# A change to a kernel

A Trainium2 kernel in Tile. Each change is traced through the code before it is run; then its result is given, and at the end why.

## The inputs

From the reference program:

~~~python
D_MODEL = 1024
BATCH = 1
SEQ = 1024
DEPTH = 2
CTX_LEN = 256
GRID_W = 64
BLOCK = 128
WINDOW = 128
ROPE_BASE = 10000.0
EPS = 1e-6
NEG_INF = -1e30
H_A = 8
HKV_A = 2
G_A = H_A // HKV_A
HD_A = 64
SCALE_A = HD_A ** -0.5
H_B = 8
Q_LORA = 384
KV_LORA = 256
NOPE_B = 64
ROPE_B = 32
V_B = 64
SCALE_B = (NOPE_B + ROPE_B) ** -0.5
W_C = 512
CONV_K = 3
W_BRANCH = 512
IN_SIZES = (H_A * HD_A, HKV_A * HD_A, HKV_A * HD_A, W_BRANCH,
            Q_LORA, KV_LORA, ROPE_B, W_BRANCH,
            W_C, W_C, W_C, W_BRANCH,
            D_MODEL, D_MODEL, D_MODEL)
D_IN = sum(IN_SIZES)
kernel_name = "hybrid_gated_branch_diffusion_trunk"
_drawn_inputs = setup_inputs
def setup_inputs(seed: int = 0) -> dict:
    key = jax.random.key(seed)
    ks = jax.random.split(key, 17)
    f32 = jnp.float32
    def nrm(k, shape, scale):
        return jax.random.normal(k, shape, f32) * scale
    return {
        "x": nrm(ks[0], (BATCH, SEQ, D_MODEL), 1.0),
        "c": nrm(ks[1], (BATCH, D_MODEL), 1.0),
        "ctx": nrm(ks[2], (BATCH, CTX_LEN, D_MODEL), 1.0),
        "c_ctx": nrm(ks[3], (D_MODEL,), 1.0),
        "w_mod": nrm(ks[4], (DEPTH, D_MODEL, 3 * D_MODEL), 0.5 * D_MODEL ** -0.5),
        "b_mod": nrm(ks[5], (DEPTH, 3 * D_MODEL), 0.01),
        "g_pre": 1.0 + nrm(ks[6], (DEPTH, D_MODEL), 0.05),
        "g_post": 1.0 + nrm(ks[7], (DEPTH, D_MODEL), 0.05),
        "w_in": nrm(ks[8], (DEPTH, D_MODEL, D_IN), D_MODEL ** -0.5),
        "sink": nrm(ks[9], (DEPTH, H_A), 1.0),
        "g_qa": 1.0 + nrm(ks[10], (DEPTH, Q_LORA), 0.05),
        "w_qb": nrm(ks[11], (DEPTH, Q_LORA, H_B * (NOPE_B + ROPE_B)), Q_LORA ** -0.5),
        "g_kva": 1.0 + nrm(ks[12], (DEPTH, KV_LORA), 0.05),
        "w_kvb": nrm(ks[13], (DEPTH, KV_LORA, H_B * (NOPE_B + V_B)), KV_LORA ** -0.5),
        "conv_w": nrm(ks[14], (DEPTH, CONV_K, W_C), CONV_K ** -0.5),
        "w_branch": nrm(ks[15], (DEPTH, 3, W_BRANCH, D_MODEL), W_BRANCH ** -0.5),
        "w_o": nrm(ks[16], (DEPTH, D_MODEL, D_MODEL), D_MODEL ** -0.5),
    }
def setup_inputs(seed=0):
    import zlib
    import numpy as np
    out = dict(_drawn_inputs(seed))
    spreads = {}
    factors = {'b_mod': 3.01, 'g_post': 2.71, 'sink': 8.0, 'g_qa': 8.0, 'g_kva': 8.0}
    for name, (base, spread) in spreads.items():
        noise = np.random.default_rng([zlib.crc32(name.encode()), seed]).standard_normal(out[name].shape)
        drawn = base * np.exp(spread * noise) if base else spread * noise
        out[name] = jnp.asarray(drawn.astype(out[name].dtype))
    for name, factor in factors.items():
        out[name] = (out[name] * factor).astype(out[name].dtype)
    return out
~~~

## The kernel

This version passes the check below. Parts that the changes do not touch are left out, as marked.

~~~python
from contextlib import ExitStack
from itertools import zip_longest
import numpy as np
import concourse.bass as bass
import concourse.tile as tile
from concourse import mybir
from concourse._compat import with_exitstack
F32 = mybir.dt.float32
F32R = mybir.dt.float32r
BF16 = mybir.dt.bfloat16
AF = mybir.ActivationFunctionType
ALU = mybir.AluOpType
# ... lines 13 to 15 left out
P = 128
D = 1024
KT = D // P
SEQ = 1024
CTX = 256
T = SEQ + CTX
NX = SEQ // P
NT = T // P
DEPTH = 2
# ... lines 25 to 28 left out
H = 8
HD = 64
# ... lines 31 to 37 left out
O_QA, O_KA, O_VA, O_ZA = 0, 512, 640, 768
O_QL, O_KVL, O_KR, O_ZB = 1280, 1664, 1920, 1952
O_BC, O_CC, O_UC, O_ZC = 2464, 2976, 3488, 4000
O_GA, O_GB, O_GC = 4512, 5536, 6560
CH = [(0, 512), (512, 512), (1024, 256)]
# ... lines 43 to 46 left out
PT_BUFS = 3
KP0, KP1, VP0, QP0 = -16.0, 2.0, 2.0, -5.0
F_BUFS = 5
W_COLS = 288
class _Trunk:
# ... lines 52 to 57 left out
        self.cst = ctx.enter_context(tc.tile_pool(name="cst", bufs=1, side="left"))
        self.dr = ctx.enter_context(tc.tile_pool(name="dr", bufs=1, space=DRAM))
    def nm(self, s):
        self.n += 1
        return f"{s}_{self.n}"
    def pool(self, es, name, side="left"):
        return es.enter_context(
            self.tc.tile_pool(name=self.nm(name), bufs=1, side=side, reuse_waits="tile")
        )
    def psum(self, banks):
# ... lines 68 to 70 left out
        self.tb = banks
        self.ps = self.pses.enter_context(
            self.tc.tile_pool(name=self.nm("ps"), bufs=1, space=PSUM, reuse_waits="tile")
        )
    def bank(self):
        return self.ps.tile([P, 512], F32, tag="T", name=self.nm("T"), bufs=self.tb)
# ... lines 77 to 82 left out
    def dram(self, shape, dt, name):
        return self.dr.tile(shape, dt, tag=self.nm(name), name=self.nm(name))
    def hi_act(self, hi, src):
        self.nc.scalar.activation(hi, src, AF.Copy)
    def hi_pool(self, hi, src):
        self.nc.gpsimd.tensor_scalar(hi, src, 1.0, 1.0, op0=ALU.mult, op1=ALU.mult)
    def lo_dve(self, lo, src, hi):
        self.nc.vector.tensor_tensor(lo, src, hi.bitcast(F32), ALU.subtract)
    def mm3(self, out, lh, ll, rh, rl, start, stop):
        mm = self.nc.tensor.matmul
        mm(out, lhsT=lh, rhs=rh, start=start, stop=False)
        mm(out, lhsT=lh, rhs=rl, start=False, stop=False)
        mm(out, lhsT=ll, rhs=rh, start=False, stop=stop)
# ... lines 96 to 99 left out
    def setup(self):
        nc, a, cst = self.nc, self.a, self.cst
# ... lines 102 to 105 left out
        es = ExitStack()
# ... lines 107 to 116 left out
        pt = self.bank()
        nc.tensor.transpose(pt[:, :66], rows, self.ident[:66, :66])
        cols = cst.tile([P, 66], F32, name="cols")
# ... lines 120 to 127 left out
        sg = tmp.tile([P, 16], F32, name="sg")
# ... lines 129 to 135 left out
        self.sh = [cst.tile([P, KT, 2], F32, name=f"sh{l}") for l in range(DEPTH)]
        self.gate = [self.dram([2, D], F32, f"gate{l}") for l in range(DEPTH)]
        es.close()
    def tables(self):
        nc, a, cst = self.nc, self.a, self.cst
        es = ExitStack()
# ... lines 142 to 160 left out
        for r in (0, 32, 64):
            part = tmp.tile([P, DEPTH * H], BF16, name=self.nm("part"))
# ... lines 163 to 166 left out
    def mod_steps(self, l, cols, pool, bank, bufs):
        nc, a = self.nc, self.a
        n = 256
        def load(c0):
            raw = pool.tile([P, KT, n], F32, tag="wm", name=self.nm("wm"), bufs=bufs)
            nc.sync.dma_start(raw, a["w_mod"][l, :, c0 : c0 + n].rearrange("(k p) f -> p k f", p=P))
            bm = pool.tile([2, n], F32, tag="bm", name=self.nm("bm"), bufs=bufs)
            nc.sync.dma_start(bm, a["b_mod"][l : l + 1, c0 : c0 + n].to_broadcast([2, n]))
            return raw, bm
        def chunk(c0, got):
            raw, bm = got()
            pt = bank()
            for k in range(KT):
                nc.tensor.matmul(
                    pt[0:2, :n], lhsT=self.sc[:, k, :], rhs=raw[:, k, :], start=(k == 0), stop=(k == KT - 1)
                )
            row = pool.tile([2, n], F32, tag="mrow", name=self.nm("mrow"), bufs=2)
            nc.vector.tensor_tensor(row, pt[0:2, :n], bm, ALU.add)
            def rest():
                if c0 >= 2 * D:
                    nc.sync.dma_start(self.gate[l][:, c0 - 2 * D : c0 - 2 * D + n], row)
                else:
                    self.mod_cols(l, c0, n // P, row, bank())
            return rest
        steps = []
        for c0 in cols:
            got = self.lazy(lambda c0=c0: load(c0))
            steps.append((3.5, got, lambda c0=c0, got=got: chunk(c0, got)))
        return steps
    def mod_cols(self, l, c0, nk, row, pc):
# ... lines 197 to 200 left out
        k0 = (c0 % D) // P
# ... lines 202 to 213 left out
    def w_halves(self):
        hi = self.w.tile([P, KT, W_COLS], F32R, tag="wh", name=self.nm("wh"), bufs=2)
        lo = self.w.tile([P, KT, W_COLS], F32R, tag="wl", name=self.nm("wl"), bufs=2)
        return hi, lo
    def w_tiles(self):
        raw = self.w.tile([P, KT, W_COLS], F32, tag="raw", name=self.nm("raw"), bufs=1)
        return raw, *self.w_halves()
    def split_w(self, raw, hi, lo, kt, n):
        half = n // 2
        for c0 in (0, half):
            s = slice(c0, c0 + half)
            self.hi_act(hi[:, :kt, s], raw[:, :kt, s])
            self.lo_dve(lo[:, :kt, s], raw[:, :kt, s], hi[:, :kt, s])
        return hi, lo
    def load_w(self, src, kt, n):
        nc = self.nc
        raw, hi, lo = self.w_tiles()
        col = 0
        for s in src:
            w = s.shape[1]
            nc.sync.dma_start(raw[:, :kt, col : col + w], s.rearrange("(k p) f -> p k f", p=P))
            col += w
        assert col == n
        return self.split_w(raw, hi, lo, kt, n)
    def proj(self, wh, wl, c0, xh, xl, kt, n, bank=None):
        pt = (bank or self.bank)()
        for k in range(kt):
            self.mm3(
                pt[:, :n],
                wh[:, k, c0 : c0 + P],
                wl[:, k, c0 : c0 + P],
                xh(k),
                xl(k),
                k == 0,
                k == kt - 1,
            )
        return pt[:, :n]
    def proj_h(self, wh, wl, c0, c):
        n = CH[c][1]
        hH, hL = self.h[c]
        return self.proj(wh, wl, c0, lambda k: hH[:, k, :n], lambda k: hL[:, k, :n], KT, n)
    def win(self, c0, n):
        return self.a["w_in"][self.l, :, c0 : c0 + n]
    def alloc_hm(self, es):
        self.hm = self.pool(es, "hm", side="right")
    def hm_tiles(self, c):
        n = CH[c][1]
        return [self.hm.tile([P, KT, n], F32R, tag=f"hm{c}{j}", name=self.nm("hm")) for j in "HL"]
    def xn_tile(self, pool, bufs):
        return pool.tile([P, D], F32, tag="xn", name=self.nm("xn"), bufs=bufs)
    def h_norm(self, pool, x, xn, junk):
        nc = self.nc
        ss = pool.tile([P, 2], F32, tag="hss", name=self.nm("hss"), bufs=4)
        nc.scalar.activation(junk, x, AF.Square, accum_out=ss[:, 0:1])
        self.rstd(ss[:, 1:2], ss[:, 0:1], D)
        def rest():
            nc.vector.tensor_scalar(xn, x, ss[:, 1:2], None, op0=ALU.mult)
# ... lines 271 to 286 stand in the diff
                AF.Identity,
# ... lines 288 to 295 stand in the diff
            return self.load_w([self.a["w_branch"][self.l, i, :, g * 256 : g * 256 + 256]], 4, 256)
        for g in range(4):
            w = self.lazy(lambda g=g: load(g))
            for c in self.chunks:
                for s in range(2):
                    m = 2 * g + s
                    got = self.lazy(lambda m=m, c=c: pre(m, c))
                    def block(w=w, s=s, c=c):
                        o, n = CH[c]
                        wh, wl = w()
                        return self.proj(
                            wh, wl, s * P, lambda k: yH[:, k, o : o + n], lambda k: yL[:, k, o : o + n], 4, n
                        )
                    steps.append(
                        (
                            12 * CH[c][1] / 2400.0,
                            lambda w=w, got=got: (w(), got()),
                            lambda m=m, c=c, got=got, block=block: use(m, c, got(), block),
# ... lines 314 to 415 stand in the diff
        wh, wl = self.load_w(src, KT, n)
        for t in tiles:
            hH, hL = self.h[min(t // 4, 2)]
            o = (t % 4) * P
            pt = self.bank()
            for k in range(KT):
                self.mm3(
                    pt[:, :n],
                    hH[:, k, o : o + P],
                    hL[:, k, o : o + P],
                    wh[:, k, :n],
                    wl[:, k, :n],
                    k == 0,
                    k == KT - 1,
                )
            use(t, pt)
    def rope(self, pool, dsts, src, tab, t, nh, half):
        nc = self.nc
        if t >= NX:
            for dst in dsts:
                nc.scalar.activation(dst, src, AF.Copy)
            return
        w = nh * 2 * half
        u = pool.tile([P, 256], F32, tag="ru", name=self.nm("ru"), bufs=2)
        v = pool.tile([P, 256], F32, tag="rv", name=self.nm("rv"), bufs=2)
        u4 = u[:, :w].rearrange("p (h s f) -> p h s f", s=2, f=half)
        v4 = v[:, :w].rearrange("p (h s f) -> p h s f", s=2, f=half)
        uf = u[:, :w].rearrange("p (g f) -> p g f", f=half)
        vf = v[:, :w].rearrange("p (g f) -> p g f", f=half)
        sf = src.rearrange("p h s f -> p (h s) f")
        for i, d in ((0, uf), (1, vf)):
            nc.vector.tensor_tensor(
                d, sf, tab[:, i, t, :].unsqueeze(1).to_broadcast([P, 2 * nh, half]), ALU.mult
            )
        for dst in dsts:
            nc.gpsimd.tensor_tensor(dst[:, :, 0, :], u4[:, :, 0, :], v4[:, :, 1, :], ALU.subtract)
            nc.gpsimd.tensor_tensor(dst[:, :, 1, :], u4[:, :, 1, :], v4[:, :, 0, :], ALU.add)
    def token_major(self, lp, qp):
        nc = self.nc
        es = ExitStack()
        tp = self.pool(es, "tm")
        qt = range(self.nq)
        self.qA = qp.tile([P, self.nq, 512], F32, name=self.nm("qA"))
        self.kA = qp.tile([P, NT, 2, 2, HD], F32, name=self.nm("kA"))
        self.qlat = lp.tile([P, self.nq, QL], F32, name=self.nm("qlat"))
# ... lines 461 to 493 left out
        def use_q(i):
            def use(t, pt):
                q = self.qA[:, t, i * 256 : i * 256 + 256]
                self.rope(tp, [v4(q, 32)], v4(pt[:, :256], 32), self.ropeA, t, 4, 32)
                q_part(t, pt[:, 256:288], 320 + 32 * i, 32, 3 + i)
                if i == 1:
                    nc.vector.reduce_sum(ssq[:, t, 5:6], ssq[:, t, 1:5], axis=AX.X)
                    norm(self.qlat[:, t, :], t, 1, ssq[:, t, 5:6], QL)
# ... lines 502 to 510 left out
    def a_prepare(self, kp, tp):
# ... lines 512 to 515 left out
        for j in range(2):
            kh = kp.tile([P, T], F32R, name=self.nm("kh"))
            kl = kp.tile([P, T], F32R, name=self.nm("kl"))
            for o, n in CH:
                pt = self.bank()
                for i in range(n // P):
                    src = self.kA[:, o // P + i, j].rearrange("p d f -> p (d f)")
# ... lines 523 to 528 left out
        def step(h, c):
            o, n = CH[c]
            pt = self.bank()
            for i in range(n // P):
                src = self.qA[:, o // P + i, h * HD : h * HD + 2 * HD]
# ... lines 534 to 540 left out
    def lat_T(self, pool, src, kt, ntile, name):
        hi = pool.tile([P, kt, ntile * P], F32R, name=self.nm(name + "H"))
        lo = pool.tile([P, kt, ntile * P], F32R, name=self.nm(name + "L"))
# ... lines 544 to 552 left out
        return hi, lo, [(lambda t0=t0, k=k: step(t0, k)) for t0 in range(0, ntile, 4) for k in range(kt)]
    def b_keys(self, kp, others):
        nc, l, a = self.nc, self.l, self.a
        others = list(others)
        def other():
            if others:
                others.pop(0)()
        raw, hi, lo = self.w_tiles()
# ... lines 561 to 563 left out
        wh, wl = (flat(t).rearrange("p (k e h d) -> p k e h d", k=2, e=2, h=H) for t in (hi, lo))
# ... lines 565 to 572 left out
        wh, wl = (flat(t).rearrange("p (k e f) -> p e k f", k=2, e=2) for t in (hi, lo))
# ... lines 574 to 584 left out
        kvH, kvL, steps = self.lat_T(kp, self.kvlat, 2, NT, "kvT")
        for fn in steps:
# ... lines 587 to 640 left out
        def load(h, c):
            o, n = CH[c]
            tb = pool.tile([P, 512], F32, tag="tab", name=self.nm("tab"), bufs=bufs)
            nc.sync.dma_start(tb[:, :n], self.a["k_rope_t"][h % 2][:, o : o + n])
            return tb
        def block(h, c, got):
            o, n = CH[c]
            wh, wl = (w[:, :, h % 4] for w in ws[h // 4]())
            pt = self.proj(wh, wl, 0, lambda k: qH[:, k, o : o + n], lambda k: qL[:, k, o : o + n], 3, n, bank)
            q = pool.tile([P, 512], F32, tag="qo", name=self.nm("qo"), bufs=4)
            nc.vector.tensor_tensor(q[:, :n], pt, got()[:, :n], ALU.mult)
            nc.sync.dma_start(self.qs[h][:, o : o + n], q[:, :n])
        steps = []
# ... lines 654 to 663 left out
        def put(v, fn):
            items.append((v, len(items), fn))
        x = 0.0
        y = 0.0
        first = sum(b[0] + b[2] for b in units[0]["banks"])
        begin, ends = [], []
# ... lines 670 to 697 left out
        total = sum(c for c, _, _ in fill)
        x, at, rest = 0.0, -first - lead - 1.0, []
        for cost, pre, fn in fill:
# ... lines 701 to 706 left out
        for _, _, fn in sorted(items, key=lambda i: (round(i[0], 6), i[1])):
# ... lines 708 to 713 left out
        got = self.lazy(make)
# ... lines 715 to 776 left out
        c0, n = t0 * P, (t1 - t0) * P
        r0 = (h % 2) * 64
        other = 64 - r0
# ... lines 780 to 796 left out
    def lazy(self, make):
        box = []
        def get():
            if not box:
                box.append(make())
            return box[0]
        return get
    def attn_a(self, lp, tp, out, fill):
        nc, l = self.nc, self.l
        mm = nc.tensor.matmul
# ... lines 807 to 813 left out
            def load(h=h):
                q1 = lp.tile([P, T], F32R, tag="q1", name=self.nm("q1"), bufs=2)
                nc.sync.dma_start(q1[:, : self.tq].bitcast(F32), self.qas[h][:, : self.tq])
                return q1
# ... lines 818 to 895 left out
    def attn_b(self, tp, out, fill):
        nc = self.nc
        mm = nc.tensor.matmul
# ... lines 899 to 902 left out
        def halves(hi, lo, f):
            self.hi_act(hi, f)
            self.lo_dve(lo, f, hi)
        for h in range(H):
# ... lines 907 to 928 left out
            def score(t, t0, q, k_=k_):
# ... lines 930 to 943 left out
                steps = []
# ... lines 945 to 961 left out
                cols = (0, T) if t < NX else (SEQ, T)
                return p, (steps, *self.soft_fns(tp, parts, p, [5, 8] if t < NX else [2], cols))
            for t0, t1 in self.units():
# ... lines 965 to 976 left out
                for i, kt in enumerate(kts):
                    blocks = lambda kt=kt, pts=pts: [p(kt * P, (kt + 1) * P) for p in pts.values()]
# ... lines 979 to 991 left out
    def alloc_gated(self, es, name):
        yp = self.pool(es, name)
        yH = yp.tile([P, 4, self.tq], F32R, name=self.nm("yH"))
        yL = yp.tile([P, 4, self.tq], F32R, name=self.nm("yL"))
        return yH, yL
    def merge(self, which, yH, yL, tp, bufs, acc, put):
        nc = self.nc
        late = []
        def pre(m, c):
            o, n = CH[c]
            g = tp.tile([P, 512], F32, tag="f", name=self.nm("g"), bufs=bufs)
            a = tp.tile([P, 512], F32, tag="f", name=self.nm("a"), bufs=bufs)
            nc.sync.dma_start(g[:, :n], self.sg[which][m][:, o : o + n])
            nc.sync.dma_start(a[:, :n], acc[m][:, o : o + n])
            return g, a
        def use(m, c, loaded, block):
            n = CH[c][1]
            g, a = loaded
            ins = nc.vector.tensor_tensor(g[:, :n], block(), g[:, :n], ALU.mult)
            nc.gpsimd.tensor_tensor(a[:, :n], a[:, :n], g[:, :n], ALU.add)
            for fn in late:
                with self.tc.issue_after(ins.ins):
                    fn()
            late[:] = [lambda: put(m, c, a[:, :n])]
            if which == 0 or (m, c) == (KT - 1, self.chunks[-1]):
                late.pop()()
        return self.branch(which, yH, yL, pre, use)
    def out_gains(self, pool):
# ... lines 1020 to 1022 left out
        G = []
        for i in range(2 if self.nq == NT else 1):
            g = pool.tile([P, D], F32, name=self.nm("G"))
# ... lines 1026 to 1029 left out
    def out_proj(self, m_tiles, G, first, xin, done, begin, follow):
        nc, l, a = self.nc, self.l, self.a
        es = ExitStack()
        tp = self.pool(es, "op")
# ... lines 1034 to 1054 left out
        def ahead(at):
            ci, gi = divmod(at + 1, 4)
            if ci < len(self.chunks):
                weights(order[ci][gi])
            else:
                follow()
        for ci, c in enumerate(self.chunks):
            ts = range(CH[c][0] // P, (CH[c][0] + CH[c][1]) // P)
            rows = {}
            mH, mL = m_tiles[c]
            for gi, g in enumerate(order[ci]):
                wh, wl = weights(g)
                for t in ts:
                    if gi == 0:
                        rows[t] = (
                            tp.tile([P, D], F32, tag="orw", name=self.nm("orw"), bufs=6),
# ... lines 1071 to 1073 left out
                    o = (t * P) - CH[c][0]
                    pt = self.bank()
                    for k in range(KT):
                        self.mm3(
                            pt[:, :256],
                            mH[:, k, o : o + P],
                            mL[:, k, o : o + P],
                            wh[:, k, :256],
                            wl[:, k, :256],
                            k == 0,
                            k == KT - 1,
                        )
                    j = tp.tile([P, 256], F32, tag="junk", name=self.nm("junk"), bufs=1)
                    nc.scalar.activation(j, pt[:, :256], AF.Square, accum_out=ss[:, g : g + 1])
                    s = slice(g * 256, g * 256 + 256)
                    ins = nc.vector.tensor_tensor(
                        w[:, s], pt[:, :256], G[1 if t >= NX else 0][:, s], ALU.mult
                    )
                    if t == ts[0]:
                        ahead(4 * ci + gi)
                    if gi == 3:
                        nc.vector.reduce_sum(ss[:, 4:5], ss[:, 0:4], axis=AX.X)
                        self.rstd(ss[:, 5:6], ss[:, 4:5], D)
                        xo = tp.tile([P, D], F32, tag="xo", name=self.nm("xo"), bufs=2 if begin else 4)
                        nc.sync.dma_start(xo, xin(t))
                    with self.tc.issue_after(ins.ins):
# ... lines 1100 to 1140 stand in the diff
        xns[0]()
        rest = None
        for i, (_, _, fn) in enumerate(steps):
            for _, load, _ in steps[i : i + 3]:
                load()
            if i == 2:
# ... lines 1147 to 1164 stand in the diff
            self.nq = NX if last else NT
            self.tq = self.nq * P
            self.chunks = [0, 1] if last else [0, 1, 2]
            self.macc = [self.dram([P, T], F32, "macc") for _ in range(KT)]
# ... lines 1169 to 1182 stand in the diff
            qp = self.pool(eq, "qp")
            self.token_major(lp, qp)
            ehm.close()
            ek = ExitStack()
            kp = self.pool(ek, "ka", side="right")
            et = ExitStack()
            qH, qL, lsteps = self.lat_T(self.pool(et, "qt", side="right"), self.qlat, 3, self.nq, "qT")
            ep = ExitStack()
            steps = self.a_prepare(kp, self.pool(ep, "apr", side="right"))
            ws = self.q_weights()
            steps = steps[:2] + [ws[0]] + [s for p in zip_longest(steps[2:], lsteps) for s in p if s]
            self.b_keys(self.pool(ep, "kp", side="right"), steps)
            ws[1]()
            ep.close()
            eq.close()
            if not last:
                qp = self.pool(el, "qp")
                steps = self.b_queries(qp, ws, qH, qL, self.bank, 6)
                for i, (_, _, fn) in enumerate(steps):
                    for _, load, _ in steps[i : i + 6]:
                        load()
                    fn()
                et.close()
            el.close()
            self.psum(2)
            ey = ExitStack()
            yH, yL = self.alloc_gated(ey, "ya")
            ep = ExitStack()
            tp = self.pool(ep, "aa", side="right")
            lp = self.pool(ep, "al", side="right")
            if last:
                fill = self.b_queries(lp, ws, qH, qL, self.cbank, 2)
            else:
                fill = self.mod_steps(l, range(2 * D, 3 * D, 256), lp, self.cbank, 2)
                fill += self.mod_steps(l + 1, range(0, 3 * D, 256), lp, self.cbank, 2)
            self.attn_a(lp, tp, (yH, yL), fill)
            ep.close()
            if last:
                et.close()
            ek.close()
            eb = ExitStack()
            tp = self.pool(eb, "ab", side="right")
            def put(m, c, t):
                o, n = CH[c]
                nc.sync.dma_start(self.macc2[m][:, o : o + n], t)
            fill = self.merge(0, yH, yL, tp, F_BUFS, self.macc, put)
            self.attn_b(tp, (yH, yL), fill)
            eb.close()
            self.psum(8)
            ehm = ExitStack()
            self.alloc_hm(ehm)
            m_tiles = {c: self.hm_tiles(c) for c in self.chunks}
            ehp = ExitStack()
            G = self.out_gains(self.pool(ehp, "g", side="right"))
            def put(m, c, t):
                mH, mL = m_tiles[c]
                self.hi_act(mH[:, m, :], t)
                self.lo_dve(mL[:, m, :], t, mH[:, m, :])
            eb = ExitStack()
            steps = self.merge(1, yH, yL, self.pool(eb, "bb"), 10, self.macc2, put)
            first = self.lazy(lambda: self.load_w([a["w_o"][l, :, :256]], KT, 256))
            for i, (_, _, fn) in enumerate(steps):
                for _, load, _ in steps[i : i + 4]:
                    load()
                fn()
                if i == 3 * len(steps) // 4:
                    first()
            eb.close()
            ey.close()
            if last:
                def done(t, w):
                    nc.sync.dma_start(a["out"][0, t * P : (t + 1) * P, :], w)
# ... lines 1255 to 1260 stand in the diff
                    if t < NX:
                        nc.sync.dma_start(x1[t], w)
                    xn = self.xn_tile(hp, 6)
                    xns[min(t // 4, 2)].append(xn)
# ... lines 1265 to 1276 stand in the diff
    rows = SEQ // GRID_W
    row = np.repeat(np.arange(rows, dtype=f), GRID_W)
    col = np.tile(np.arange(GRID_W, dtype=f), rows)
    def tab(rot):
        ax = rot // 2
        inv = (f(ROPE_BASE) ** (-np.arange(0, ax, 2, dtype=f) / f(ax))).astype(f)
        ang = np.concatenate([row[:, None] * inv, col[:, None] * inv], axis=-1).astype(f)
        ang = ang.astype(np.float64)
        return np.stack([np.cos(ang), np.sin(ang)]).astype(f)
    ra, rb = tab(HD), tab(RB)
    cos, sin = rb[0].T, rb[1].T
    rt = np.zeros((64, T), f)
    rt[0:16, :SEQ] = cos
    rt[16:32, :SEQ] = cos
    rt[32:48, :SEQ] = -sin
    rt[48:64, :SEQ] = sin
    rt[0:32, SEQ:] = 1.0
    one = np.ones((64, T), f)
    rope_t = np.stack([np.concatenate([one, rt]), np.concatenate([rt, one])]) * f(SCALE_B)
    q = np.arange(P)[:, None]
# ... lines 1297 to 1306 left out
def tile_hybrid_trunk(ctx: ExitStack, tc: tile.TileContext, aps):
    _Trunk(ctx, tc, aps).run()
_INS = ["x", "c", "ctx", "c_ctx", "w_mod", "b_mod", "g_pre", "g_post", "w_in", "sink",
        "g_qa", "w_qb", "g_kva", "w_kvb", "conv_w", "w_branch", "w_o"]
def kernel(**inputs):
# ... lines 1312 to 1317 left out
    for name, arr in every.items():
        arrays[f"in_{name}_dram"] = arr
        aps[name] = nc.dram_tensor(
            f"in_{name}_dram", arr.shape, mybir.dt.from_np(arr.dtype), kind="ExternalInput"
# ... lines 1322 to 1327 left out
~~~

## The check

Each version is built for the chip and then run in the instruction-level simulator with its race detector on. The run must end, and the outputs must be finite and agree with the reference within bounds. A version can fail by a data race, a semaphore race, a deadlock, NaN or inf, wrong values, a read of memory that it has not written, or a refusal by the build. The simulator fills memory that was never written with NaN and refuses most reads of bytes that still belong to an earlier tile. Tile gives a tile its slot at its first write; tiles of one tag take their slots in the order in which the code first writes them, while other ready work may be reordered; a deadlock over slots is found when the kernel is built.

## Change 1, to the kernel above

~~~diff
--- before.py
+++ after.py
@@ -271,16 +271,13 @@
         return rest
     def h_chunk(self, pool, l, c, xns, ks=range(KT)):
         nc = self.nc
-        n = CH[c][1]
+        o, n = CH[c]
         who = 1 if c == 2 else 0
-        if ks[0] == 0:
-            self.h[c] = self.hm_tiles(c)
-        hH, hL = self.h[c]
         for k in ks:
             pt = self.bank()
             for i, xn in enumerate(xns):
                 nc.tensor.transpose(pt[:, i * P : (i + 1) * P], xn[:, k * P : (k + 1) * P], self.ident)
-            hf = pool.tile([P, 512], F32, tag="hf", name=self.nm("hf"), bufs=3)
+            hf = pool.tile([P, 512], F32, tag="hf", name=self.nm("hf"), bufs=4)
             nc.scalar.activation(
                 hf[:, :n],
                 pt[:, :n],
@@ -288,8 +285,17 @@
                 scale=self.A[l][:, k, who : who + 1],
                 bias=self.sh[l][:, k, who : who + 1],
             )
-            self.hi_pool(hH[:, k, :], hf[:, :n])
-            self.lo_dve(hL[:, k, :], hf[:, :n], hH[:, k, :])
+            nc.sync.dma_start(self.hT[:, k, o : o + n], hf[:, :n])
+    def load_h(self, pool):
+        for c, (o, n) in enumerate(CH):
+            self.h[c] = self.hm_tiles(c)
+            hH, hL = self.h[c]
+            for d in range(0, n, 256):
+                f = pool.tile([P, KT, 256], F32, tag="hraw", name=self.nm("hraw"), bufs=2)
+                nc = self.nc
+                nc.sync.dma_start(f, self.hT[:, :, o + d : o + d + 256])
+                self.hi_act(hH[:, :, d : d + 256], f)
+                self.lo_dve(hL[:, :, d : d + 256], f, hH[:, :, d : d + 256])
     def branch(self, i, yH, yL, pre, use):
         steps = []
         def load(g):
@@ -314,102 +320,232 @@
                         )
                     )
         return steps
-    def conv_branch(self, first, ready, close):
+    B12, B11, B22, B21, T1, T2, T3, T4 = range(8)
+    def alloc_T(self, es):
+        n = self.tq // 4
+        self.tch = [(0, n), (2 * n, n)]
+        pool = self.pool(es, "T", side="right")
+        self.T = [
+            [[pool.tile([P, 7, n], F32R, name=self.nm("T")) for _ in "HL"] for _ in range(KT // 2)]
+            for _ in self.tch
+        ]
+    def build_T(self, pool, q, k):
+        nc = self.nc
+        o, n = self.tch[q]
+        f = pool.tile([P, 8, n], F32, tag="tf", name=self.nm("tf"), bufs=2)
+        for i in range(2):
+            nc.sync.dma_start(
+                f[:, 2 * i : 2 * i + 2, :],
+                self.hT[:, k + i * (KT // 2), o : o + 2 * n].rearrange("p (s f) -> p s f", s=2),
+            )
+        for d, a, b in (
+            (self.T1, self.B12, self.B11),
+            (self.T3, self.B22, self.B12),
+            (self.T2, self.B22, self.T1),
+            (self.T4, self.B21, self.T2),
+        ):
+            nc.gpsimd.tensor_tensor(f[:, d, :], f[:, a, :], f[:, b, :], ALU.subtract)
+        hi, lo = self.T[q][k]
+        for s in (slice(1, 4), slice(4, 8)):
+            d = slice(s.start - 1, s.stop - 1)
+            self.hi_act(hi[:, d, :], f[:, s, :])
+            self.lo_dve(lo[:, d, :], f[:, s, :], hi[:, d, :])
+    def strassen(self, wp, xp, cols, qs, use):
+        nc = self.nc
+        half = KT // 2
+        raw = wp.tile([P, KT, 256], F32, tag="sraw", name=self.nm("sraw"), bufs=1)
+        if cols[1] == cols[0] + P:
+            nc.sync.dma_start(raw, self.win(cols[0], 256).rearrange("(k p) f -> p k f", p=P))
+        else:
+            for i, c0 in enumerate(cols):
+                nc.sync.dma_start(
+                    raw[:, :, i * P : (i + 1) * P], self.win(c0, P).rearrange("(k p) f -> p k f", p=P)
+                )
+        A11, A12, A21, A22 = (
+            raw[:, k : k + half, m : m + P] for m in (0, P) for k in (0, half)
+        )
+        g = nc.gpsimd
+        def total(a, b, op):
+            t = wp.tile([P, half, P], F32, tag="ssum", name=self.nm("ssum"), bufs=4)
+            g.tensor_tensor(t, a, b, op)
+            return t
+        S1 = total(A21, A22, ALU.add)
+        S2 = total(S1, A11, ALU.subtract)
+        S3 = total(A11, A21, ALU.subtract)
+        S4 = total(A12, S2, ALU.subtract)
+        def halves(src):
+            hi = wp.tile([P, half, P], F32R, tag="sh", name=self.nm("sh"), bufs=self.sring)
+            lo = wp.tile([P, half, P], F32R, tag="sl", name=self.nm("sl"), bufs=self.sring)
+            self.hi_act(hi, src)
+            self.lo_dve(lo, src, hi)
+            return hi, lo
+        def new():
+            return xp.tile([P, 320], F32, tag="px", name=self.nm("px"), bufs=self.pring)
+        X, Y, Z, t1, t16, t165 = ({} for _ in range(6))
+        def product(bank, w, s, first):
+            hi, lo = halves(w)
+            for q in qs:
+                n = self.tch[q][1]
+                if first:
+                    bank[q] = self.bank()
+                out = bank[q][:, :n]
+                for k in range(half):
+                    tH, tL = (t[:, s - 1, :] for t in self.T[q][k])
+                    mm = nc.tensor.matmul
+                    mm(out, lhsT=hi[:, k], rhs=tH, start=first and k == 0, stop=False, skip_group_check=True)
+                    mm(out, lhsT=hi[:, k], rhs=tL, start=False, stop=False, skip_group_check=True)
+                    mm(out, lhsT=lo[:, k], rhs=tH, start=False, stop=k == half - 1, skip_group_check=True)
+        def plus(into, bank, other, q):
+            n = self.tch[q][1]
+            nc.vector.tensor_tensor(into[:, :n], bank[q][:, :n], other[:, :n], ALU.add)
+        product(X, A11, self.B11, True)
+        for q in qs:
+            t1[q] = new()
+            nc.scalar.activation(t1[q][:, : self.tch[q][1]], X[q][:, : self.tch[q][1]], AF.Copy)
+        product(Y, S2, self.T2, True)
+        for q in qs:
+            t16[q] = new()
+            plus(t16[q], Y, t1[q], q)
+        product(X, A12, self.B21, False)
+        for q in qs:
+            use((0, 0), q, X[q], None, new)
+        product(Y, S1, self.T1, False)
+        for q in qs:
+            t165[q] = new()
+            plus(t165[q], Y, t1[q], q)
+        product(Z, S3, self.T3, True)
+        for q in qs:
+            plus(t165[q], Z, t165[q], q)
+            use((1, 1), q, None, t165[q], new)
+        product(Y, S4, self.B22, False)
+        for q in qs:
+            plus(t1[q], Y, t1[q], q)
+            use((0, 1), q, None, t1[q], new)
+        product(Z, A22, self.T4, False)
+        for q in qs:
+            plus(t16[q], Z, t16[q], q)
+            use((1, 0), q, None, t16[q], new)
+    def tokens(self, q, j):
+        o, n = self.tch[q]
+        return (o if j else o + n), n
+    def put_z(self, dst, o, n, t):
+        for a, b, d in ((0, SEQ, 1), (SEQ, T, 3)):
+            lo, hi = max(o, a), min(o + n, b)
+            if lo < hi:
+                self.nc.sync.dma_start(dst[:, lo + d : hi + d], t[:, lo - o : hi - o])
+    def in_blocks(self, wp, xp):
+        nc = self.nc
+        def gate(dst, m0):
+            def use(part, q, src, t, new):
+                i, j = part
+                o, n = self.tokens(q, j)
+                p = t or new()
+                nc.scalar.activation(p[:, :n], (src if t is None else t)[:, :n], AF.Sigmoid)
+                nc.sync.dma_start(dst[m0 + i][:, o : o + n], p[:, :n])
+            return use
+        def silu(dst, m0):
+            def use(part, q, src, t, new):
+                i, j = part
+                o, n = self.tokens(q, j)
+                p = new()
+                x = (src if t is None else t)[:, :n]
+                nc.scalar.activation(p[:, :n], x, AF.Sigmoid)
+                if t is None:
+                    nc.vector.tensor_tensor(p[:, :n], x, p[:, :n], ALU.mult)
+                else:
+                    nc.gpsimd.tensor_tensor(p[:, :n], x, p[:, :n], ALU.mult)
+                nc.sync.dma_start(dst[m0 + i][:, o : o + n], p[:, :n])
+            return use
+        def pair(act, put):
+            got = {}
+            def use(part, q, src, t, new):
+                i, j = part
+                o, n = self.tokens(q, j)
+                if t is None:
+                    t = new()
+                    nc.scalar.activation(t[:, :n], src[:, :n], AF.Copy)
+                if i == 1 and act:
+                    s = new()
+                    nc.scalar.activation(s[:, :n], t[:, :n], AF.Sigmoid)
+                    nc.gpsimd.tensor_tensor(t[:, :n], t[:, :n], s[:, :n], ALU.mult)
+                if (q, j) not in got:
+                    got[q, j] = t
+                    return
+                u = got.pop((q, j))
+                nc.gpsimd.tensor_tensor(t[:, :n], t[:, :n], u[:, :n], ALU.mult)
+                put(o, n, t)
+            return use
+        jobs = []
+        for j in range(4):
+            jobs.append(((O_CC + j * P, O_UC + j * P), lambda j=j: pair(False, lambda o, n, t: self.put_z(self.z[j], o, n, t))))
+        for j in range(4):
+            def put(o, n, t, j=j):
+                nc.sync.dma_start(self.bz[j][:, o : o + n], t[:, :n])
+            jobs.append(((O_BC + j * P, O_ZC + j * P), lambda put=put: pair(True, put)))
+        for off, ng, dst, kind in (
+            (O_GC, 4, self.sgc, gate),
+            (O_ZA, 2, self.sz[0], silu),
+            (O_GA, 4, self.sg[0], gate),
+            (O_ZB, 2, self.sz[1], silu),
+            (O_GB, 4, self.sg[1], gate),
+        ):
+            for g in range(ng):
+                c0 = off + g * 256
+                jobs.append(((c0, c0 + P), lambda dst=dst, g=g, kind=kind: kind(dst, 2 * g)))
+        return [(lambda qs, cols=cols, mk=mk: self.strassen(wp, xp, cols, qs, mk())) for cols, mk in jobs]
+    def in_proj(self):
+        eT, ew = ExitStack(), ExitStack()
+        self.alloc_T(eT)
+        self.sring, self.pring = 5, 13
+        wp = self.pool(ew, "sw")
+        xp = self.pool(ew, "sx")
+        eb = ExitStack()
+        bp = self.pool(eb, "tb")
+        blocks = self.in_blocks(wp, xp)
+        for q in range(2):
+            for k in range(KT // 2):
+                self.build_T(bp, q, k)
+            blocks[0]([q])
+        eb.close()
+        for b in blocks[1:]:
+            b([0, 1])
+        ew.close()
+        eT.close()
+    def c_branch(self):
         nc, l = self.nc, self.l
         es = ExitStack()
         tp = self.pool(es, "ct")
-        segs = [(0, SEQ, 1)] + ([(SEQ, CTX, SEQ + 3)] if self.nq == NT else [])
-        zo = [1, 513, SEQ + 3]
-        for jp in range(2):
-            js = [2 * jp, 2 * jp + 1]
-            zp, y = {}, {}
-            wh, wl = first() if jp == 0 else self.load_w([self.win(O_CC + jp * 256, 256)], KT, 256)
-            for j in js:
-                zp[j] = tp.tile([P, T + 4], F32, tag="t5", name=self.nm("zp"), bufs=5)
-                for e in (0, SEQ + 1, SEQ + 2, T + 3):
-                    nc.gpsimd.memset(zp[j][:, e : e + 1], 0.0)
-            for c in self.chunks:
-                if c + 1 < len(CH) and c + 1 not in self.h:
-                    ready(c + 1)
-                for j in js:
-                    pt = self.proj_h(wh, wl, (j % 2) * P, c)
-                    nc.scalar.activation(zp[j][:, zo[c] : zo[c] + CH[c][1]], pt, AF.Copy)
-            if jp == 0:
-                close()
-                yp = self.pool(es, "yc", side="right")
-                yH = yp.tile([P, 4, T], F32R, name=self.nm("yH"))
-                yL = yp.tile([P, 4, T], F32R, name=self.nm("yL"))
-            wh, wl = self.load_w([self.win(O_UC + jp * 256, 256)], KT, 256)
-            for j in js:
-                for c in self.chunks:
-                    pt = self.proj_h(wh, wl, (j % 2) * P, c)
-                    z = zp[j][:, zo[c] : zo[c] + CH[c][1]]
-                    nc.vector.tensor_tensor(z, pt, z, ALU.mult)
-                y[j] = tp.tile([P, T + 4], F32, tag="t5", name=self.nm("y"), bufs=5)
+        yH = tp.tile([P, 4, self.tq], F32R, name=self.nm("yH"))
+        yL = tp.tile([P, 4, self.tq], F32R, name=self.nm("yL"))
+        for c in self.chunks:
+            o, n = CH[c]
+            z0 = o + (3 if c == 2 else 1)
+            for j in range(4):
+                z = tp.tile([P, 514], F32, tag="z", name=self.nm("z"), bufs=3)
+                nc.sync.dma_start(z[:, : n + 2], self.z[j][:, z0 - 1 : z0 + n + 1])
+                b = tp.tile([P, 512], F32, tag="bz", name=self.nm("bz"), bufs=3)
+                nc.sync.dma_start(b[:, :n], self.bz[j][:, o : o + n])
                 w = [self.conv[l][t][:, j : j + 1] for t in range(3)]
-                for o, n, z0 in segs:
-                    yy = y[j][:, o : o + n]
-                    z = zp[j]
-                    nc.gpsimd.tensor_scalar(yy, z[:, z0 : z0 + n], w[1], 1.0, op0=ALU.mult, op1=ALU.mult)
-                    nc.vector.scalar_tensor_tensor(yy, z[:, z0 - 1 : z0 - 1 + n], w[0], yy, ALU.mult, ALU.add)
-                    nc.vector.scalar_tensor_tensor(yy, z[:, z0 + 1 : z0 + 1 + n], w[2], yy, ALU.mult, ALU.add)
-            wh, wl = self.load_w([self.win(O_BC + jp * 256, 256)], KT, 256)
-            for j in js:
-                for c in self.chunks:
-                    o, n = CH[c]
-                    pt = self.proj_h(wh, wl, (j % 2) * P, c)
-                    yy = y[j][:, o : o + n]
-                    nc.vector.tensor_tensor(yy, pt, yy, ALU.mult)
-            wh, wl = self.load_w([self.win(O_ZC + jp * 256, 256)], KT, 256)
-            for j in js:
-                for c in self.chunks:
-                    o, n = CH[c]
-                    pt = self.proj_h(wh, wl, (j % 2) * P, c)
-                    sg = tp.tile([P, 512], F32, tag="sg", name=self.nm("sg"), bufs=2)
-                    nc.scalar.activation(sg[:, :n], pt, AF.Sigmoid)
-                    nc.vector.tensor_tensor(sg[:, :n], pt, sg[:, :n], ALU.mult)
-                    yy = y[j][:, o : o + n]
-                    nc.gpsimd.tensor_tensor(yy, yy, sg[:, :n], ALU.mult)
-                    self.hi_act(yH[:, j, o : o + n], yy)
-                    self.lo_dve(yL[:, j, o : o + n], yy, yH[:, j, o : o + n])
-        for g in range(4):
-            gh, gl = self.load_w([self.win(O_GC + g * 256, 256)], KT, 256)
-            sgs = []
-            for s in range(2):
-                sg = tp.tile([P, T + 4], F32, tag="t5", name=self.nm("sgc"), bufs=5)
-                for c in self.chunks:
-                    o, n = CH[c]
-                    nc.scalar.activation(sg[:, o : o + n], self.proj_h(gh, gl, s * P, c), AF.Sigmoid)
-                sgs.append(sg)
-            wh, wl = self.load_w([self.a["w_branch"][l, 2, :, g * 256 : g * 256 + 256]], 4, 256)
-            for s in range(2):
-                t = sgs[s]
-                for c in self.chunks:
-                    o, n = CH[c]
-                    pt = self.proj(
-                        wh, wl, s * P, lambda k: yH[:, k, o : o + n], lambda k: yL[:, k, o : o + n], 4, n
-                    )
-                    nc.vector.tensor_tensor(t[:, o : o + n], pt, t[:, o : o + n], ALU.mult)
-                nc.sync.dma_start(self.macc[2 * g + s][:, : self.tq], t[:, : self.tq])
-        es.close()
-    def gates(self):
-        nc = self.nc
-        es = ExitStack()
-        tp = self.pool(es, "gt")
-        jobs = [(O_ZA, 2, self.sz[0], True), (O_GA, 4, self.sg[0], False)]
-        jobs += [(O_ZB, 2, self.sz[1], True), (O_GB, 4, self.sg[1], False)]
-        for off, ng, dst, silu in jobs:
-            for g in range(ng):
-                wh, wl = self.load_w([self.win(off + g * 256, 256)], KT, 256)
-                for s in range(2):
-                    t = tp.tile([P, T], F32, tag="g5", name=self.nm("g5"), bufs=4)
-                    for c in self.chunks:
-                        o, n = CH[c]
-                        pt = self.proj_h(wh, wl, s * P, c)
-                        nc.scalar.activation(t[:, o : o + n], pt, AF.Sigmoid)
-                        if silu:
-                            nc.vector.tensor_tensor(t[:, o : o + n], pt, t[:, o : o + n], ALU.mult)
-                    nc.sync.dma_start(dst[2 * g + s][:, : self.tq], t[:, : self.tq])
+                yt = tp.tile([P, 512], F32, tag="yt", name=self.nm("yt"), bufs=2)
+                y = yt[:, :n]
+                nc.gpsimd.tensor_scalar(y, z[:, 1 : n + 1], w[1], 1.0, op0=ALU.mult, op1=ALU.mult)
+                nc.vector.scalar_tensor_tensor(y, z[:, :n], w[0], y, ALU.mult, ALU.add)
+                nc.vector.scalar_tensor_tensor(y, z[:, 2 : n + 2], w[2], y, ALU.mult, ALU.add)
+                nc.vector.tensor_tensor(y, b[:, :n], y, ALU.mult)
+                self.hi_act(yH[:, j, o : o + n], y)
+                self.lo_dve(yL[:, j, o : o + n], y, yH[:, j, o : o + n])
+        def pre(m, c):
+            o, n = CH[c]
+            g = tp.tile([P, 512], F32, tag="f", name=self.nm("g"), bufs=6)
+            nc.sync.dma_start(g[:, :n], self.sgc[m][:, o : o + n])
+            return g
+        def use(m, c, g, block):
+            o, n = CH[c]
+            nc.vector.tensor_tensor(g[:, :n], block(), g[:, :n], ALU.mult)
+            nc.sync.dma_start(self.macc[m][:, o : o + n], g[:, :n])
+        for _, load, fn in self.branch(2, yH, yL, pre, use):
+            load()
+            fn()
         es.close()
     def tok_group(self, src, n, tiles, use):
         nc = self.nc
@@ -1100,41 +1236,38 @@
                         step()
                     if gi == 3:
                         late.append(lambda t=t, w=w, ss=ss, xo=xo: finish(t, w, ss, xo))
-                if ci == 1 and begin and gi == 0:
+                if ci and begin and gi == 0:
                     begin(self.chunks[ci - 1])
         while late:
             step()
+        if begin:
+            begin(self.chunks[-1])
         es.close()
     def run(self):
         nc, a = self.nc, self.a
         self.psum(8)
         self.setup()
-        ew = ExitStack()
-        self.w = self.pool(ew, "w")
         x1 = self.dram([NT, P, D], F32, "x1")
         xsrc = lambda t: (
             a["x"][0, t * P : (t + 1) * P, :] if t < NX else a["ctx"][0, (t - NX) * P : (t - NX + 1) * P, :]
         )
-        ehm = ExitStack()
-        self.alloc_hm(ehm)
         self.h = {}
         self.l = 0
+        self.hT = self.dram([P, KT, T], F32, "hT")
         ehp = ExitStack()
-        hp = self.pool(ehp, "hp", side="right")
+        hp = self.pool(ehp, "hp")
         def norms(c):
             xns = []
             for t in range(CH[c][0] // P, (CH[c][0] + CH[c][1]) // P):
-                xn = self.xn_tile(hp, 8)
+                xn = self.xn_tile(hp, 10)
                 nc.sync.dma_start(xn, xsrc(t))
                 junk = hp.tile([P, D], F32, tag="xj", name=self.nm("xj"), bufs=1)
                 self.h_norm(hp, xn, xn, junk)()
                 xns.append(xn)
             return xns
-        def begin(c):
-            self.h_chunk(hp, 0, c, xns[c]())
         emp = ExitStack()
         mp = self.pool(emp, "mp", side="right")
-        steps = self.mod_steps(0, [c0 + d for c0 in range(0, D, 256) for d in (D, 0)], mp, self.bank, 3)
+        steps = self.mod_steps(0, [c0 + d for c0 in (0, 512, 256, 768) for d in (D, 0)], mp, self.bank, 3)
         for _, load, _ in steps[:2]:
             load()
         xns = [self.lazy(lambda c=c: norms(c)) for c in range(3)]
@@ -1147,18 +1280,21 @@
                 self.tables()
             if i == 5:
                 xns[1]()
-                first = self.lazy(lambda: self.load_w([self.win(O_CC, 256)], KT, 256))
-                first()
             then = fn()
             if rest:
                 rest()
             rest = then
             if i > 2 and i % 2:
-                self.h_chunk(hp, 0, 0, xns[0](), range(i - 3, i - 1))
+                k0 = (0, 4, 2, 6)[i // 2 - 1]
+                self.h_chunk(hp, 0, 0, xns[0](), range(k0, k0 + 2))
         rest()
-        self.h_chunk(hp, 0, 0, xns[0](), range(KT - 2, KT))
-        xns[2]()
+        self.h_chunk(hp, 0, 0, xns[0](), range(6, 8))
+        for c in (1, 2):
+            self.h_chunk(hp, 0, c, xns[c]())
         emp.close()
+        ehp.close()
+        zero = self.cst.tile([P, 4], F32, name="zero")
+        nc.gpsimd.memset(zero, 0.0)
         for l in range(DEPTH):
             self.l = l
             last = l == DEPTH - 1
@@ -1169,14 +1305,27 @@
             self.macc2 = [self.dram([P, T], F32, "macc2") for _ in range(KT)]
             self.sz = [[self.dram([P, T], F32, "sz") for _ in range(4)] for _ in range(2)]
             self.sg = [[self.dram([P, T], F32, "sg") for _ in range(KT)] for _ in range(2)]
+            self.sgc = [self.dram([P, T], F32, "sgc") for _ in range(KT)]
+            self.z = [self.dram([P, T + 4], F32, "z") for _ in range(4)]
+            self.bz = [self.dram([P, T], F32, "bz") for _ in range(4)]
             self.krs = self.dram([64, T], F32, "krs")
             self.kns = [self.dram([P, T], F32, "kns") for _ in range(4)]
             self.qas = [self.dram([P, T], F32, "qas") for _ in range(H)]
             self.qs = [self.dram([P, T], F32, "qs") for _ in range(H)]
             self.vas = self.dram([P, NT, 4 * HD], F32, "vas")
             self.vs = self.dram([P, NT, H * HD], F32, "vs")
-            self.conv_branch(first, begin, ehp.close)
-            self.gates()
+            for z in self.z:
+                for e in (0, SEQ + 1, SEQ + 2, T + 3):
+                    nc.sync.dma_start(z[:, e : e + 1], zero[:, :1])
+            self.in_proj()
+            ew = ExitStack()
+            self.w = self.pool(ew, "w")
+            self.c_branch()
+            ehm = ExitStack()
+            self.alloc_hm(ehm)
+            ehr = ExitStack()
+            self.load_h(self.pool(ehr, "hr"))
+            ehr.close()
             el = ExitStack()
             lp = self.pool(el, "lp")
             eq = ExitStack()
@@ -1255,6 +1404,7 @@
                 self.out_proj(m_tiles, G, first(), lambda t: x1[t], done, None, lambda: None)
             else:
                 self.h.clear()
+                self.hT = self.dram([P, KT, T], F32, "hT")
                 hp = self.pool(ehp, "hp", side="right")
                 xns = {0: [], 1: [], 2: []}
                 def done(t, w):
@@ -1265,12 +1415,10 @@
                     return self.h_norm(hp, w, xn, xn)
                 def begin(c, l=l + 1):
                     self.h_chunk(hp, l, c, xns[c])
-                follow = self.lazy(lambda: self.load_w([a["w_in"][1, :, O_CC : O_CC + 256]], KT, 256))
-                self.out_proj(m_tiles, G, first(), xsrc, done, begin, follow)
-                first = follow
-        ehp.close()
-        ehm.close()
-        ew.close()
+                self.out_proj(m_tiles, G, first(), xsrc, done, begin, lambda: None)
+            ehp.close()
+            ehm.close()
+            ew.close()
         self.pses.close()
 def _consts():
     f = np.float32
~~~

### Trace

1. The diff, hunk by hunk.
- `h_chunk`: no `hm` tiles; `hf` bufs 3 to 4; f32 rows go to the DRAM tile `hT`. New `load_h`: tag `hraw`, bufs 2, fills `hm`.
- `conv_branch` and `gates` are replaced by `alloc_T`, `build_T`, `strassen`, `in_blocks`, `in_proj` and `c_branch`. New tag names: `tf`, `sraw`, `ssum`, `sh`, `sl`, `px`, `bz`, `yt`. New DRAM tiles: `sgc`, `z`, `bz`, `hT`.
- `out_proj`: `begin` runs for every chunk, the last after the flush.
- `run`: column order (0, 512, 256, 768), `xn` bufs 10, `hp` on the left, `w` and `hm` opened per layer, a `zero` tile.

2. `hT` writers before readers. Layer 0 writes k pairs at i=3, 5, 7 with `k0 = (0, 4, 2, 6)[i // 2 - 1]` = 0, 4, 2, then `range(6, 8)`. At i=3 steps 0 and 1 (c0=0) have run their `rest`, so k=0,1 have scale and shift. At i=5 steps 2 and 3 (c0=512, k=4,5) are done, and i=7 has c0=256. The last pair follows `rest()`. Chunks 1 and 2 follow in a loop. All of [P, 8, 1280] is written before `in_proj`.

3. The algebra. `f` holds B12 (tokens o to o+n), B11 (o+n to o+2n), then B22 and B21 from k+4. T1=B12-B11, T3=B22-B12, T2=B22-T1, T4=B21-T2. With P1=A11·B11, t1 is P1 and t16 is P1+S2·T2. X gains A12·B21, giving C11. Y gains S1·T1, so t165=P1+S2T2+S1T1; adding S3·T3 gives C22. Y gains S4·B22; Y+t1 is C12. Z gains A22·T4; Z+t16 is C21, the sign carried by the reversed T4. `tokens` gives j=1 offset o and j=0 offset o+n, which matches. Stored indices s-1 run over 0..6 in a tile seven wide. The values come out right.

4. Do the reopened PSUM groups keep their sums? Only the first matmul on X, Y or Z has `start`. By the Trainium skill's PSUM page, a matmul without that flag adds where the bit is set, and ScalarE or VectorE reads do not change bits. Each bank holds one product chain, six of the eight banks per call; Tile orders bank reads against later writes. The accumulation is sound.

5. The `px` ring of 13. A silu call on both q makes 14 tiles: t1 at 0,1, t16 at 2,3, p00 at 4,5, t165 at 6,7, p11 at 8,9, p01 at 10,11, p10 at 12,13. By tile 13 a slot comes free: t1[0], for one, was last read with tile 10. By tile 15 t16[0] is free too, last read with tile 12. A pair call makes at most 12, and what `got` holds is popped in the same call. No wait points forward; this ring cannot deadlock.

6. Operand legality. GpSimd reads `f`, `raw`, `ssum` and `px`, all SBUF: silu sends a PSUM source to `nc.vector`, and pair copies it through ScalarE first. VectorE takes one PSUM input at a time. Legal.

7. The conv edges. `z` columns 0, 1025, 1026 and 1283 are zeroed. Chunk 0 reads 0..513, chunk 1 512..1025, chunk 2 1026..1283. `put_z` fills 1..1024 and 1027..1282. Every byte read is written; in layer 1 (tq=1024) only chunks 0 and 1 are read.

8. `begin` in `out_proj`: at ci=2 the gi=0 pass has just two tiles, so are all four finishes of chunk 1 done? The shown `step()` runs once per tile and the appends at gi=3 are interleaved with steps. If a step takes every entry, only work of the last two tiles remains and two steps can serve it. The body of `step` is left out, so nothing is concluded against it.

9. Space in `in_proj`, layer 0, n = 1280//4 = 320, bytes per partition.
- `T`: 7·320·4 = 8,960 a tile; 2 q × 4 k × 2 halves = 16 tiles, 143,360.
- `sw`: `sraw` 8·256·4 = 8,192; `ssum` 4·2,048 = 8,192; `sh` 5·2,048 = 10,240; `sl` 10,240; together 36,864.
- `sx`: 13·320·4 = 16,640.
- `tb`: `tf` 2·(8·320·4) = 20,480.
Are they all live at once? `eb.close()` comes after the loop whose body runs both `self.build_T(bp, q, k)` and `blocks[0]([q])`, and the block writes every tag of `sw` and `sx` at full ring while `tb` is open. The sum is 217,344 bytes, and `cst` (identity, tables, scales, `zero`) is on top.

10. The limit. The Trainium skill's SBUF page gives 224 KiB active and about 208 KiB usable after the 16 KiB descriptor scratch: 212,992 bytes. 217,344 exceeds that by 4,352 before `cst`. Could the kernel run without the scratch? Against 229,376 there would be 12,032 left for `cst`, which might fit; the construction of the builder object is left out. The passing code gives a hint: in `out_proj`, `bufs=2 if begin else 4` for `xo`. With begin its old sum is w 46,080 + hm 81,920 + g 12,288 + xn 24,576 + hf 6,144 + orw 24,576 + junk 1,024 + xo 8,192 = 204,800; two more `xo` would make 212,992 plus `cst`, which goes past 212,992 but lies below 229,376. That choice agrees with the 208 KiB limit.

11. Other phases. After `tb` closes, `in_proj` holds 196,864 plus `cst`. `out_proj` with the fourth `hf` holds 206,848 plus `cst` and small tiles. Both are below 212,992 with several KiB for `cst`. The build phase of layer 0 is the sole excess; in layer 1, n=256 shrinks it.

12. Weighing. Dataflow, signs, edges and rings close. The space in the first `build_T` phase does not: 217,344 bytes against 212,992, certain on every schedule and met in the build. The remaining doubt is whether the unseen set-up frees the scratch. The forecast is a refusal for lack of SBUF.

Verdict before the run: the build refuses it (chance of passing: 27 in 100).

### Result

The version was refused by the build.

~~~text
ValueError: Not enough space for pool "tb_313" with 20 kb per partition, max_allocated=0 in MemoryType.SB. There was 10.40625 kb per partition left
  Pool allocated at kernel.py:64
  line 1473, in kernel: tile_hybrid_trunk(tc, aps)
~~~

## Trying a fix

Steps 9 and 10 found this overflow. The refused pool `tb_313` is `bp`: its 20 kb is `tf` at `bufs=2`, while 10.40625 kb is left. The repair must save at least 9.59375 kb; one `tf` buffer saves 10 kb and leaves the rings that `px` and `sh` need untouched.

~~~diff
--- before.py
+++ after.py
@@ -333,5 +333,5 @@
         nc = self.nc
         o, n = self.tch[q]
-        f = pool.tile([P, 8, n], F32, tag="tf", name=self.nm("tf"), bufs=2)
+        f = pool.tile([P, 8, n], F32, tag="tf", name=self.nm("tf"), bufs=1)
         for i in range(2):
             nc.sync.dma_start(
~~~

One `tf` tile is 8·320·4 = 10,240 bytes, 10 kb, so the pool fits with 0.40625 kb over. Each `build_T` finishes with `f` before the next writes it, so the single slot adds no circular wait. Later totals fit: `out_proj` needs 202 kb of the 202.65625 kb shown free, before small tiles. The doubts are the unseen `step` before `begin` on chunk 1 and the bounds for the new algebra. Chance of passing: 70 in 100.

The patched version passed the check.

The run confirms that the pools fit with one `tf` buffer and that the outputs agree in the simulator; the patched version was not run on a chip. The patch cures the fault. It gives up loading the next `f` while the last one is still being read. Shorter `sh` and `sl` rings, `self.sring` at 2, would free 12 kb instead, which no run tested.

## Why change 1 failed

The rule is that pools open together must fit in one partition, each taken at the sum over its tags of the tag's `bufs` times its largest tile's bytes. The refusal and the space left come from the message, the sizes from the code. On the 208 KiB figure of the Trainium skill's SBUF page, `cst` likely holds about 5 KiB. Before the change `T`, `sw`, `sx` and `tb` did not exist, and `conv_branch` called `close()` before it opened `yc`.

On a chip. The build refuses this version, so no program exists and nothing reaches a chip.

The trace in hindsight. Step 9 decided it, with its sum of 217,344 bytes. One statement there is false: the block "writes every tag of `sw` and `sx` at full ring while `tb` is open". `blocks[0]([q])` is a pair with act False on one q, and takes 4 `px` tiles a call, 8 over both, out of 13. The sum stands if a pool is sized by its `bufs`, as the 20 kb in the message shows for `tb`.

Step 10 took the limit from the skill page, used the `xo` choice as a hint, and could see neither the builder's construction nor the size of `cst`. The result settles that the pools do not fit; it does not by itself show which limit applies, since `cst` is not printed. Step 8 rested on the unseen `step`. The patched version leaves `out_proj` as it was and passes, so the order around `begin` holds there for the check, as do the algebra and the rings of steps 3 to 5. The byte totals of step 9 agree with the recount.

To carry over. When a change opens a staging pool while large operand and ring pools are still open, add up `bufs` times tile bytes for all of them at the larger layer's n, and leave room for `cst`, before following the dataflow.
